# A change to a kernel

A Trainium2 kernel in Tile for eight cores. Each change is traced through the code before it is run; then its result is given, and at the end why.

## The inputs

From the reference program:

~~~python
D_MODEL = 2048
BATCH = 1
SEQ = 256
DEPTH = 1
HEAD_DIM = 128
A_HEADS = 8
DIL_PATTERNS = ((128, 1), (512, 4), (2048, 16))
B_Q_HEADS = 8
B_KV_HEADS = 2
GRID_W = 64
ROPE_THETA = 10000.0
Q_BLOCK = 128
NORM_EPS = 1e-6
PEER_HEADS = 8
PEER_N_KEYS = 128
PEER_N_EXPERTS = PEER_N_KEYS * PEER_N_KEYS
PEER_QUERY_DIM = 256
PEER_TOPK = 16
TOKEN_BLOCK = 128
A_WIDTH = A_HEADS * HEAD_DIM
B_Q_WIDTH = B_Q_HEADS * HEAD_DIM
B_KV_WIDTH = B_KV_HEADS * HEAD_DIM
MIX_WIDTH = A_WIDTH + B_Q_WIDTH
IN_COLS = 3 * A_WIDTH + B_Q_WIDTH + 2 * B_KV_WIDTH
kernel_name = "hybrid_dilated_gqa_peer_encoder"
_drawn_inputs = setup_float32
def setup_float32(seed: int = 0) -> dict:
    key = jax.random.key(0)
    ks = jax.random.split(key, 12)
    f32 = jnp.float32
    x = jax.random.normal(ks[0], (BATCH, SEQ, D_MODEL), f32)
    norm1_g = 1.0 + 0.02 * jax.random.normal(ks[1], (DEPTH, D_MODEL), f32)
    w_in = jax.random.normal(ks[2], (DEPTH, D_MODEL, IN_COLS), f32) * D_MODEL ** -0.5
    q_norm_g = 1.0 + 0.02 * jax.random.normal(ks[3], (DEPTH, HEAD_DIM), f32)
    k_norm_g = 1.0 + 0.02 * jax.random.normal(ks[4], (DEPTH, HEAD_DIM), f32)
    w_out = jax.random.normal(ks[5], (DEPTH, MIX_WIDTH, D_MODEL), f32) * MIX_WIDTH ** -0.5
    norm2_g = 1.0 + 0.02 * jax.random.normal(ks[6], (DEPTH, D_MODEL), f32)
    peer_w_query = jax.random.normal(ks[7], (DEPTH, D_MODEL, PEER_HEADS * PEER_QUERY_DIM), f32) * D_MODEL ** -0.5
    peer_sub_keys = jax.random.normal(ks[8], (DEPTH, PEER_HEADS, 2, PEER_N_KEYS, PEER_QUERY_DIM // 2), f32) * (PEER_QUERY_DIM // 2) ** -0.5
    peer_u = jax.random.normal(ks[9], (DEPTH, PEER_N_EXPERTS, D_MODEL), f32) * D_MODEL ** -0.5
    peer_v = jax.random.normal(ks[10], (DEPTH, PEER_N_EXPERTS, D_MODEL), f32) * PEER_HEADS ** -0.5
    final_norm_g = 1.0 + 0.02 * jax.random.normal(ks[11], (D_MODEL,), f32)
    return {"x": x, "norm1_g": norm1_g, "w_in": w_in, "q_norm_g": q_norm_g,
            "k_norm_g": k_norm_g, "w_out": w_out, "norm2_g": norm2_g,
            "peer_w_query": peer_w_query, "peer_sub_keys": peer_sub_keys,
            "peer_u": peer_u, "peer_v": peer_v, "final_norm_g": final_norm_g}
def setup_float32(seed=0):
    import zlib
    import numpy as np
    out = dict(_drawn_inputs(seed))
    spreads = {}
    factors = {'norm1_g': 3.409,
     'q_norm_g': 7.441,
     'k_norm_g': 8.0,
     'final_norm_g': 8.462,
     'norm2_g': 7.006}
    for name, (base, spread) in spreads.items():
        noise = np.random.default_rng([zlib.crc32(name.encode()), seed]).standard_normal(out[name].shape)
        drawn = base * np.exp(spread * noise) if base else spread * noise
        out[name] = __import__('jax').numpy.asarray(drawn.astype(out[name].dtype))
    for name, factor in factors.items():
        out[name] = (out[name] * factor).astype(out[name].dtype)
    return out
def setup_inputs():
    return {k: jnp.asarray(v).astype(jnp.bfloat16) for k, v in setup_float32(0).items()}
~~~

## The kernel

This version passes the check below. Parts that the changes do not touch are left out, as marked.

~~~python
import math
import ml_dtypes
import numpy as np
import concourse.bass as bass
from concourse import mybir
BF = mybir.dt.bfloat16
F32 = mybir.dt.float32
I32 = mybir.dt.int32
U32 = mybir.dt.uint32
FR = mybir.dt.float32r
A = mybir.AluOpType
AF = mybir.ActivationFunctionType
AX = mybir.AxisListType
G = [list(range(8))]
KB = 1024
EPS = 1e-6
SC = 128 ** -0.5
def input_shard_spec():
    return {
        "peer_u": (None, ("core_a", "core_b", "hbm"), None),
        "peer_v": (None, ("core_a", "core_b", "hbm"), None),
    }
def _consts():
    i = np.arange(128)
    ident = np.eye(128)
    iota = np.tile(i[None, :], (128, 1))
# ... lines 27 to 40 left out
    bias = np.stack([lm - 2.0 ** -(h + 1.0) * d for h in range(8)])
    bhi = bias.astype(ml_dtypes.bfloat16)
    bias = np.concatenate([bhi, (bias - bhi.astype(np.float64)).astype(ml_dtypes.bfloat16)], axis=2)
# ... lines 44 to 47 left out
    codes = np.tile(np.array(codes, dtype=np.int32)[None, :], (128, 1))
    return cb, rope, np.ascontiguousarray(bias), np.ascontiguousarray(codes)
SEG = ((0, 1, 16), (1, 2, 8), (2, 4, 5), (4, 8, 3), (8, 16, 1))
MAN = {mybir.EngineType.PE, mybir.EngineType.DVE, mybir.EngineType.Activation}
NC = sum((b - a) * n for a, b, n in SEG)
def exchange(tc, out, in_, stream=None, **kw):
    with tc.collective(replica_groups=G, shared_outs=[out], sems=1, stream=stream) as cc:
        (r,) = cc.sems
        n = cc.remote_dma_broadcast_einops(out, in_, remote_sem=r, **kw)
        cc.wait_inc(r, n, acquire=[out])
def kernel(tc, ins, outs):
# ... lines 59 to 66 left out
    with tc.sbuf_pool(name="big", bufs=1) as big, tc.sbuf_pool(name="sm", bufs=1) as sm, tc.psum_pool(name="ps", bufs=8) as pp:
        def ps(shape=(128, 512), dt=F32):
            return pp.tile(list(shape), dt, name="ps", tag="ps")
        def at(kb, shape, dt, name):
            return big.tile(list(shape), dt, name=name, offset=int(kb * KB))
        def st(shape, dt, name):
            return sm.tile(list(shape), dt, name=name)
        UT = [at(4 * i, [128, 8, 128, 2], BF, f"ut{i}") for i in range(16)]
# ... lines 75 to 94 left out
        bias = at(26, [128, 2, 384], BF, "bias")
# ... lines 96 to 103 left out
        def dep(x, y, sync=True):
            c = mybir.DependencyClass.Sync if sync else mybir.DependencyClass.NoSync
            tc.add_manual_dep(x.ins, y.ins.name, mybir.DependencyInfo(c, mybir.DependencyReason.DATA), reason="order")
# ... lines 107 to 116 left out
        def load_w(w, c0):
            for h in range(4):
                nc.sync.dma_start(out=w[:, 4 * h:4 * h + 4], in_=wi[:, 4 * h:4 * h + 4, bass.ds(pid * 128 + c0, 128)])
# ... lines 120 to 126 left out
        def load_late(g):
            def wva_(h):
                dep(nc.sync.dma_start(out=wva[:, 4 * h:4 * h + 4], in_=wi[:, 4 * h:4 * h + 4, bass.ds(pid * 128 + 2048, 128)]), g)
            dep(nc.sync.dma_start(out=bias[:], in_=bias_d[bass.ds(pid, 1)].rearrange("a p (h c) -> (a p) h c", h=2)), g)
            for h in (0, 2, 1, 3):
                wva_(h)
            wov = ins["w_out"][0].rearrange("(a R p) c -> p a R c", a=2, R=8)
            for a in (0, 1):
                for h in range(2):
                    dep(nc.sync.dma_start(out=wo[:, a, 4 * h:4 * h + 4], in_=wov[:, a, 4 * h:4 * h + 4, bass.ds(pid * 256, 256)]), g)
        def load_wq(qs, g):
            wqv = ins["peer_w_query"][0].rearrange("(R q i j) c -> R q i j c", R=8, q=8, i=16)
            for q in qs:
                d = nc.sync.dma_start(out=wq[:, q], in_=wqv[:, q, :, :, bass.ds(pid * 256, 256)])
                if g is not None:
                    dep(d, g)
        def load_skn(g):
            dep(nc.sync.dma_start(out=skn[:], in_=ins["peer_sub_keys"][0, bass.ds(pid, 1)].rearrange("a c n d -> n (a c) d")), g)
        def load_cb(g):
            dep(nc.sync.dma_start(out=cb[:, 1:7], in_=cbv[:, 1:7]), g)
            dep(nc.sync.dma_start(out=codes[:], in_=codes_d[:]), g)
        def load_u(i, gate=None):
            u = at(64 + 4 * i, [128, 4, 512], BF, f"u{i}")
            ul = ins["peer_u"][0, 128 * i:128 * i + 128].rearrange("(c el) (a f) -> el a c f", el=32, a=4)
            for a in range(4):
                d = nc.sync.dma_start(out=u[32 * a:32 * a + 32], in_=ul[:, a])
                if gate is not None:
                    dep(d, gate)
            return u
        def trans_u(i, u):
            uu = u[:].rearrange("p c f -> p (c f)").bitcast(U32).rearrange("p (c b q i) -> p q c b i", c=4, b=2, q=8)
            nc.vector.transpose(out=UT[i][:].rearrange("p q e j -> p (q e j)").bitcast(U32).rearrange("p (q c e) -> p q c e", q=8, c=4), in_=uu)
        us = []
# ... lines 160 to 173 left out
        def warm(n, src=None):
            p = ps()
            for _ in range(n):
                if src is None:
                    nc.tensor.matmul(p[:], lhsT=wz[:, 0:128], rhs=wz[:], start=True, stop=True)
                else:
                    nc.tensor.matmul(p[:, 0:256], lhsT=wzs[:], rhs=src, start=True, stop=True)
        rops = {}
        def rstd_of(ms, name, w=2, eps=True):
            if eps:
                m = st([ms.shape[0], w], F32, name + "m")
                nc.gpsimd.tensor_scalar(out=m[:], in0=ms, scalar1=EPS, scalar2=None, op0=A.add)
                ms = m[:]
            r = st([ms.shape[0], w], F32, name)
            rops[name] = nc.gpsimd.tensor_tensor(out=r[:], in0=ms, in1=nhalf[0:ms.shape[0], 0:w], op=A.pow)
            return r
        def diag(col, name):
            dg = at(24, [128, 2, 128], F32, name + "d") if name == "r1b" else st([128, 2, 128], F32, name + "d")
            for t in range(2):
                nc.vector.tensor_scalar(out=dg[:, t], in0=idf[:], scalar1=col[:, t:t + 1], scalar2=None, op0=A.mult)
            return dg
        def rowcast(col, name, dg):
            p = ps() if name == "r1b" else pr2
            nc.tensor.matmul(p[:, 0:256], lhsT=ones[:], rhs=dg[:].rearrange("p t n -> p (t n)"), start=True, stop=True)
            r = at(42, [128, 256], F32, name) if name == "r1b" else st([128, 256], F32, name)
            nc.scalar.copy(out=r[:], in_=p[:, 0:256])
            return r
# ... lines 201 to 204 left out
        dm = st([128, 4], F32, "dm")
        pkq = ps((128, 2, 192))
        def conv(dst, src, h):
            nc.vector.tensor_copy(out=dst[:, 4 * h:4 * h + 4], in_=src[:, 4 * h:4 * h + 4])
        with tc.manual_schedule(engines=MAN):
# ... lines 210 to 232 left out
            for h in range(4):
                conv(wkq[:, :, 64:192], wqb, h)
                for k in range(4 * h, 4 * h + 4):
                    for t in range(2):
                        nc.tensor.matmul(pkq[:, t], lhsT=xf[:, k, 128 * t:128 * t + 128], rhs=wkq[:, k], start=k == 0 and t == 0, stop=k == 15, skip_group_check=True)
            for t in range(2):
                nc.scalar.activation(out=(sqj if t else sqk)[:], in_=xt[t][:], func=AF.Square, scale=2048 ** -0.5, accum_out=ss1[:, t:t + 1])
            nc.scalar.copy(out=kvs[:], in_=pkq[:, :, 0:64])
            r1 = rstd_of(ss1[:], "r1")
        for t in range(2):
            nc.gpsimd.tensor_copy(out=xs[:, t], in_=xt[t][:, bass.ds(pid * 256, 256)])
        exchange(tc, kvr[:], kvs[:], stream="kv", repeat="R p a f -> S p R a f")
        def mktab(tab, g, after=None):
            o = nc.gpsimd.tensor_tensor(out=tab[:, 0], in0=rope[:, 0], in1=g[:].unsqueeze(1).to_broadcast([128, 2, 128]), op=A.mult)
            if after is not None:
                dep(o, after)
            for e in range(2):
                o = nc.gpsimd.tensor_tensor(out=tab[:, 1, :, e::2], in0=rope[:, 1, :, e::2], in1=g[:, 1 - e::2].unsqueeze(1).to_broadcast([128, 2, 64]), op=A.mult)
                if after is not None:
                    dep(o, after)
        mktab(tq, gq)
        def hd_pass(p, w, k0=0, k1=16):
            for k in range(k0, k1):
                nc.tensor.matmul(p[:, 0:256], lhsT=w[:, k], rhs=xf[:, k], start=k == 0, stop=k == 15)
# ... lines 257 to 259 left out
        def rope_src(i):
            if i == 0:
                return pkq[:, :, 64:192].rearrange("p t (s f) -> p t s f", s=2)
            return kvr[:, bass.ds(b4, 2)].rearrange("p s t f -> p t s f")
        def sv(a):
            return a.rearrange("p t (s f) -> p t s f", s=2)
        def rope_sq(i):
            q = rope_src(i)
            ssq = st([128, 2], F32, f"ssq{i}")
            for t in range(2):
                nc.scalar.activation(out=sqs[:].rearrange("p (s f) -> p s f", s=2), in_=q[:, t], func=AF.Square, scale=r1[:, t:t + 1], accum_out=ssq[:, t:t + 1])
            m = st([128, 2], F32, f"rn{i}m")
            nc.gpsimd.tensor_scalar(out=m[:], in0=ssq[:], scalar1=1.0 / 128, scalar2=EPS, op0=A.mult, op1=A.add)
            return rstd_of(m[:], f"rn{i}", 2, False)
        def rope_a(i, tab):
            q = rope_src(i)
            rop2 = at(16 + i, [128, 2, 128], F32, f"rop2{i}")
            for e in range(2):
                nc.vector.tensor_tensor(out=sv(rop2[:])[:, :, :, e::2], in0=q[:, :, :, 1 - e::2], in1=sv(tab[:, 1])[:, :, :, e::2], op=A.mult)
            return rop2
        def rope_b1(i, tab):
            ropd = at(18 + i, [128, 2, 128], F32, f"ropd{i}")
            nc.vector.tensor_tensor(out=sv(ropd[:]), in0=rope_src(i), in1=sv(tab[:, 0]), op=A.mult)
            return ropd
        def rope_b(i, tab, rop2):
            ropd = at(18 + i, [128, 2, 128], F32, f"ropd{i}")
            nc.vector.tensor_tensor(out=sv(ropd[:]), in0=rope_src(i), in1=sv(tab[:, 0]), op=A.mult)
            nc.vector.tensor_tensor(out=ropd[:], in0=ropd[:], in1=rop2[:], op=A.add)
            return ropd
        def rope_fin(i, ropd, rn):
            for t in range(2):
                if i:
                    nc.vector.tensor_scalar(out=ropd[:, t], in0=ropd[:, t], scalar1=rn[:, t:t + 1], scalar2=r1[:, t:t + 1], op0=A.mult, op1=A.mult)
                else:
                    nc.scalar.activation(out=ropd[:, t], in_=ropd[:, t], func=AF.Copy, scale=rn[:, t:t + 1])
        def rope_tr(i, ropd, p=None):
            p = p or ps()
            for t in range(2):
                nc.tensor.transpose(p[:, 128 * t:128 * t + 128], ropd[:, t], idf[:])
            qt = at(22 + i, [128, 256], FR, f"bT{i}")
            if i:
                nc.scalar.copy(out=qt[:], in_=p[:, 0:256])
            else:
                nc.scalar.activation(out=qt[:], in_=p[:, 0:256], func=AF.Copy, scale=SC)
            qkT[i] = qt
        mixr = []
# ... lines 306 to 310 left out
        with tc.manual_schedule(engines=MAN):
# ... lines 312 to 319 left out
            dg1 = diag(r1, "r1b")
            gdg = nc.vector.tensor_copy(out=dm[:, 0:1], in_=r1[:, 0:1])
            load_late(gdg)
            conv(wkf, wka, 3)
            hd_pass(pka, wkf, 12, 16)
            rd0 = rope_b(0, tq, rp0)
            rr0 = st([128, 2], F32, "rr0")
            rops["rr0"] = nc.gpsimd.tensor_tensor(out=rr0[:], in0=rn0[:], in1=r1[:], op=A.mult)
            mktab(tk, gk, rops["rr0"])
            g2f = st([128, 2], F32, "g2f")
            dep(nc.gpsimd.tensor_copy(out=g2f[:], in_=g2c[:]), rops["rr0"])
            rope_fin(0, rd0, rr0)
            pqa = ps()
            r1b = rowcast(r1, "r1b", dg1)
            for h in range(3):
                conv(wqf, wqa, h)
                hd_pass(pqa, wqf, 4 * h, 4 * h + 4)
            nc.scalar.copy(out=xhi[:, 0:4], in_=xf[:, 0:4])
            nc.vector.scalar_tensor_tensor(out=kaT[:], in0=pka[:, 0:256], scalar=SC, in1=r1b[:], op0=A.mult, op1=A.mult)
            dep(nc.gpsimd.tensor_copy(out=xhi[:, 8:12], in_=xf[:, 8:12]), rops["rr0"])
            conv(wqf, wqa, 3)
            hd_pass(pqa, wqf, 12, 16)
            rn1 = rope_sq(1)
            rope_tr(0, rd0)
            dep(nc.gpsimd.tensor_copy(out=xhi[:, 12:16], in_=xf[:, 12:16]), rops["rn1"])
            for t in range(2):
                dep(nc.gpsimd.tensor_scalar(out=vb[:, t].rearrange("p (s f) -> p s f", s=2), in0=kvr[:, bass.ds(b4 + 2, 2), t], scalar1=r1[:, t:t + 1], scalar2=None, op0=A.mult), rops["rn1"])
            nc.scalar.copy(out=xhi[:, 4:8], in_=xf[:, 4:8])
            rp1 = rope_a(1, tk)
            rd1 = rope_b1(1, tk)
            nc.vector.tensor_tensor(out=qaT[:], in0=pqa[:, 0:256], in1=r1b[:], op=A.mult)
            nc.vector.tensor_tensor(out=rd1[:], in0=rd1[:], in1=rp1[:], op=A.add)
            sA = [ps(), ps()]
            sB = [ps(), ps()]
            pk1 = ps()
            pva = [ps(), ps()]
            def va_pass(h):
                for t in range(2):
                    for k in range(4 * h, 4 * h + 4):
                        nc.tensor.matmul(pva[t][:, 0:128], lhsT=xhi[:, k, 128 * t:128 * t + 128], rhs=wva[:, k], start=k == 0, stop=k == 15)
            for t in range(2):
                for h in range(2):
                    nc.tensor.matmul(sA[t][:, 0:256], lhsT=idb, rhs=bias[:, h, 128 - 128 * t:384 - 128 * t], start=h == 0, stop=False)
            mx = st([128, 2, 2], F32, "mx")
            smx = st([128, 2, 2], F32, "smx")
            rc = st([128, 2, 2], F32, "rc")
            pe = [[at(58 + a + 0.5 * t, [128, 256], BF, f"pe{a}{t}") for t in range(2)] for a in range(2)]
            def smax(a, sc_):
                for t in range(2):
                    nc.vector.tensor_reduce(out=mx[:, a, t:t + 1], in_=sc_[t][:, 0:256], axis=AX.X, op=A.max, negate=True)
            def sexp(a, sc_):
                for t in range(2):
                    nc.scalar.activation(out=pe[a][t][:], in_=sc_[t][:, 0:256], func=AF.Exp, bias=mx[:, a, t:t + 1], scale=1.0, accum_out=smx[:, a, t:t + 1])
            def soft2(a, ts=(0, 1)):
                for t in ts:
                    nc.vector.reciprocal(out=rc[:, a, t:t + 1], in_=smx[:, a, t:t + 1])
                    nc.vector.tensor_scalar(out=pe[a][t][:], in0=pe[a][t][:], scalar1=rc[:, a, t:t + 1], scalar2=None, op0=A.mult)
            def ptr(a, t):
                p = ps((128, 2, 128), BF)
                for kt in range(2):
                    nc.tensor.transpose(p[:, kt], pe[a][t][:, 128 * kt:128 * kt + 128], idb)
                pT = at(60 + a + 0.5 * t, [128, 2, 128], BF, f"pT{a}{t}")
                (nc.scalar.copy if a and not t else nc.vector.tensor_copy)(out=pT[:], in_=p[:])
                return pT
            mr = [[None, None], [None, None]]
            def pv(a, t, pT, v):
                o = ps()
                for kt in range(2):
                    nc.tensor.matmul(o[:, 0:128], lhsT=v[:, kt], rhs=pT[:, kt], start=kt == 0, stop=kt == 1)
                mo = st([128, 128], BF, f"mo{a}{t}")
                g = (nc.vector.tensor_copy if a and t else nc.scalar.copy)(out=mo[:], in_=o[:, 0:128])
                mr[a][t] = at(128 + 4 * a + 2 * t, [128, 8, 128], BF, f"mr{a}{t}")
                exchange(tc, mr[a][t][:], mo[:], stream=f"m{a}{t}", repeat="R p t -> S p R t")
                return g
            for t in range(2):
                nc.tensor.matmul(sA[t][:, 0:256], lhsT=qaT[:, 128 * t:128 * t + 128], rhs=kaT[:], start=False, stop=True)
            va_pass(0)
            rope_fin(1, rd1, rn1)
# ... lines 398 to 406 left out
            va_pass(3)
            soft2(0)
            for t in range(2):
                nc.scalar.activation(out=va[:, t], in_=pva[t][:, 0:128], func=AF.Copy, scale=r1[:, t:t + 1])
            pTA = [ptr(0, 0), ptr(0, 1)]
            soft2(1)
            gate0 = pv(0, 0, pTA[0], va)
            gate1 = pv(0, 1, pTA[1], va)
            pT10 = ptr(1, 0)
            pT11 = ptr(1, 1)
            pv(1, 0, pT10, vb)
            gate1 = pv(1, 1, pT11, vb)
        load_wq(range(1), None)
        load_wq(range(1, 3), gate0)
        load_wq(range(3, 8), gate1)
        load_skn(gate1)
        iotai = st([128, 128], I32, "iotai")
        nc.gpsimd.iota(iotai[:], pattern=[[1, 128]], base=0, channel_multiplier=0)
        msk = st([128, 3], I32, "msk")
        for c, v in enumerate((-128, -256, 127)):
            nc.gpsimd.iota(msk[:, c:c + 1], pattern=[[0, 1]], base=v, channel_multiplier=0)
        m15 = st([128, 2], I32, "m15")
        for c, v in enumerate((240, 15)):
            nc.gpsimd.iota(m15[:, c:c + 1], pattern=[[0, 1]], base=v, channel_multiplier=0)
        iok = st([128, 2, 16, 16], BF, "iok")
        for c, v in enumerate((16, 1)):
            nc.gpsimd.iota(iok[:, c], pattern=[[v, 16], [0, 16]], base=0, channel_multiplier=0, allow_small_or_imprecise_dtypes=True)
        fgb = at(176, [128, 256], BF, "fgb")
        x1b = st([128, 2, 256], BF, "x1b")
        x1q = at(60, [128, 2, 256], BF, "x1q")
        hT = at(144, [128, 16, 256], BF, "hT")
        ohA = at(128, [128, 4, 128, 8], BF, "ohA")
        ohB = at(152, [128, 4, 128, 8], BF, "ohB")
        io8 = at(52, [128, 128, 8], BF, "io8")
        dep(nc.gpsimd.iota(io8[:], pattern=[[1, 128], [0, 8]], base=0, channel_multiplier=0, allow_small_or_imprecise_dtypes=True), gate1)
        gr_ = [at(136 + 4 * h, [128, 8, 16, 16], BF, f"grr{h}") for h in range(2)]
        gsth = [at(160 + 4 * h, [128, 8, 16, 16], BF, f"gst{h}") for h in range(2)]
        hh = [at(28 + 4 * h, [128, 16, 128], BF, f"hh{h}") for h in range(2)]
        V = [None] * 16
        def trans(i):
            trans_u(i, us[i])
        x1s = at(177, [128, 8, 2, 256], BF, "x1s")
        NRAW = 4
        def mm(i, p, q0, q1):
            for q in range(q0, q1):
                for j in range(2):
                    if i >= NRAW:
                        nc.tensor.matmul(p[:, 0:256], lhsT=UT[i][:, q, :, j], rhs=x1s[:, q, j], start=(q == 0 and j == 0), stop=(q == 7 and j == 1))
                        continue
                    for t in range(2):
                        nc.tensor.matmul(p[:, 128 * t:128 * t + 128], lhsT=UT[i][:, q, :, j], rhs=x1t[t][j][:, q], start=(q == 0 and j == 0 and t == 0), stop=(q == 7 and j == 1), skip_group_check=True)
        def evac(i, p, r2b):
            if i < NRAW:
                nc.scalar.activation(out=hT[:, i], in_=act[:, i], func=AF.Gelu_apprx_tanh)
            else:
                nc.scalar.activation(out=hT[:, i], in_=p[:, 0:256], func=AF.Gelu_apprx_tanh)
        def chunk(i, r2b):
            p = ps()
            mm(i, p, 0, 8)
            evac(i, p, r2b)
        with tc.manual_schedule(engines=MAN):
            px = [[ps(), ps()], [ps(), ps()]]
            wos = wo[:].rearrange("p a R (m j) -> p a R j m", j=2)
            xsv = xs[:].rearrange("p t (m j) -> p t j m", j=2)
            for t in range(2):
                for j in range(2):
                    nc.tensor.matmul(px[t][j][:, 0:128], lhsT=xsv[:, t, j], rhs=idb, start=True, stop=False)
            for t in range(2):
                for j in range(2):
                    for R in range(8):
                        nc.tensor.matmul(px[t][j][:, 0:128], lhsT=wos[:, 0, R, j], rhs=mr[0][t][:, R], start=False, stop=False)
            x1gs = [st([128, 2, 128], BF, f"x1g{t}") for t in range(2)]
            for t in range(2):
                for j in range(2):
                    for R in range(8):
                        nc.tensor.matmul(px[t][j][:, 0:128], lhsT=wos[:, 1, R, j], rhs=mr[1][t][:, R], start=False, stop=R == 7)
                    if j == 0:
                        gate = nc.vector.tensor_scalar(out=x1gs[t][:, 0], in0=px[t][0][:, 0:128], scalar1=g2f[:, 0:1], scalar2=None, op0=A.mult)
                        gx = gate
                    else:
                        gate = nc.scalar.activation(out=x1gs[t][:, 1], in_=px[t][1][:, 0:128], func=AF.Copy, scale=g2f[:, 1:2])
                    exchange(tc, x1t[t][j][:], x1gs[t][:, j], stream=f"x1{t}{j}", repeat="R (x i) t -> S (R i) x t", sizes=dict(i=16))
                for j in range(2):
                    nc.scalar.activation(out=x1q[:, j, 128 * t:128 * t + 128], in_=px[t][j][:, 0:128], func=AF.Square, scale=2048 ** -0.5)
            p = ps()
            for t in range(2):
                for j in range(2):
                    nc.tensor.matmul(p[:, t:t + 1], lhsT=x1q[:, j, 128 * t:128 * t + 128], rhs=onb[:], start=j == 0, stop=j == 1)
            ss2p = st([128, 2], F32, "ss2p")
            gate = nc.vector.tensor_scalar(out=ss2p[:], in0=p[:, 0:2], scalar1=EPS / 8, scalar2=None, op0=A.add)
            ss2r = st([128, 8, 2], F32, "ss2r")
            exchange(tc, ss2r[:], ss2p[:], stream="ss", repeat="R p t -> S p R t")
            us += [load_u(0, gate), load_u(1, gate)]
            for t in range(2):
                for j in range(2):
                    nc.scalar.copy(out=x1b[:, j, 128 * t:128 * t + 128], in_=px[t][j][:, 0:128])
            x1r = st([128, 8, 2, 32], BF, "x1r")
            exchange(tc, x1r[:], x1b[:], stream="xr", rearrange="R m j (S t) -> S m R j t")
            us += [load_u(i, gate) for i in range(2, 5)]
            load_cb(gate)
            us += [load_u(i, gate) for i in range(5, 14)]
            ss2 = st([128, 2], F32, "ss2")
            nc.vector.tensor_reduce(out=ss2[:], in_=ss2r[:].rearrange("p R t -> p t R"), axis=AX.X, op=A.add)
            r2 = rstd_of(ss2[:], "r2", 2, False)
            dg2 = diag(r2, "r2b")
            trans(0)
            qTb = at(132, [128, 2, 256], BF, "qTb")
            pq = [ps(), ps()]
            def query(t, j):
                sl = slice(128 * t, 128 * t + 128)
                for c in range(2):
                    for q in range(8):
                        nc.tensor.matmul(pq[c][:, sl], lhsT=wq[:, q, j, 128 * c:128 * c + 128], rhs=x1t[t][j][:, q], start=(q == 0 and j == 0), stop=(q == 7 and j == 1))
                    if t == 1 and j == 1:
                        nc.scalar.copy(out=qTb[:, c], in_=pq[c][:, 0:256])
            query(0, 0)
            query(0, 1)
            query(1, 0)
            skp = ps((128, 2, 128), BF)
            skT = st([128, 2, 128], BF, "skT")
            for c in range(2):
                nc.tensor.transpose(skp[:, c], skn[:, c], idb)
            nc.scalar.copy(out=skT[:], in_=skp[:])
            query(1, 1)
            trans(1)
            pr2 = ps()
            pc = [ps() for _ in range(4)]
            r2b = rowcast(r2, "r2b", dg2)
            p = ps()
            for t in range(2):
# ... lines 537 to 540 left out
            nc.vector.scalar_tensor_tensor(out=sci[:], in0=p[:].bitcast(I32).rearrange("p (a n) -> p a n", a=4), scalar=msk[:, 0:1], in1=iotai[:].unsqueeze(1).to_broadcast([128, 4, 128]), op0=A.bitwise_and, op1=A.bitwise_or)
            mm(0, pc[0], 0, 8)
            for q in range(0, 8, 4):
                for j in range(2):
                    for t in range(2):
                        nc.gpsimd.tensor_tensor(out=x1s[:, q:q + 4, j, 128 * t:128 * t + 128], in0=x1t[t][j][:, q:q + 4], in1=r2b[:, 128 * t:128 * t + 128].unsqueeze(1).to_broadcast([128, 4, 128]), op=A.mult)
            mm(1, pc[1], 0, 8)
            top = st([128, 2, 2, 16], F32, "top")
            scr = st([128, 4, 128], F32, "scr")
            tc4 = [(t, c) for t in range(2) for c in range(2)]
            for t, c in tc4:
                nc.vector.max(out=top[:, t, c, 0:8], in_=sc[:, 2 * t + c])
            trans(2)
            mm(2, pc[2], 0, 8)
            for t, c in tc4:
                nc.vector.match_replace(out=scr[:, 2 * t + c], in_to_replace=top[:, t, c, 0:8], in_values=sc[:, 2 * t + c], imm_value=-3e38)
            trans(3)
            mm(3, pc[3], 0, 8)
            act = at(152, [128, 4, 256], F32, "act")
            for i in range(4):
                nc.scalar.copy(out=act[:, i], in_=pc[i][:, 0:256])
                nc.gpsimd.tensor_tensor(out=act[:, i], in0=act[:, i], in1=r2b[:], op=A.mult)
            x1c = st([128, 2, 32, 8], BF, "x1c")
            for j in range(2):
                nc.gpsimd.tensor_copy(out=x1c[:, j], in_=x1r[:, :, j].rearrange("p c t -> p t c"))
            for t, c in tc4:
                nc.vector.max(out=top[:, t, c, 8:16], in_=scr[:, 2 * t + c])
            trans(4)
            idxi = st([128, 2, 2, 16], I32, "idxi")
            nc.vector.tensor_tensor(out=idxi[:].rearrange("p t c n -> p (t c n)"), in0=top[:].bitcast(I32).rearrange("p t c n -> p (t c n)"), in1=msk[:, 2:3].to_broadcast([128, 64]), op=A.bitwise_and)
            idr = at(54, [128, 2, 2, 16, 16], BF, "idr")
            for c in range(2):
                nc.scalar.copy(out=idr[:, c], in_=idxi[:, :, c].unsqueeze(3).to_broadcast([128, 2, 16, 16]))
            cand = st([128, 2, NC], F32, "cand")
            o = 0
            for a0, a1, nq in SEG:
                na = a1 - a0
                nc.vector.tensor_tensor(
                    out=cand[:, :, o:o + na * nq].rearrange("p t (a b) -> p t a b", a=na),
                    in0=top[:, :, 0, a0:a1].unsqueeze(3).to_broadcast([128, 2, na, nq]),
                    in1=top[:, :, 1, 0:nq].unsqueeze(2).to_broadcast([128, 2, na, nq]), op=A.add)
                o += na * nq
            ci = cand[:].bitcast(I32)
            nc.vector.scalar_tensor_tensor(out=ci, in0=ci, scalar=msk[:, 1:2], in1=codes[:].unsqueeze(1).to_broadcast([128, 2, NC]), op0=A.bitwise_and, op1=A.bitwise_or)
            best = st([128, 2, 16], F32, "best")
            for t in range(2):
                nc.vector.max(out=best[:, t, 0:8], in_=cand[:, t])
            nbm = st([128, 2], F32, "nbm")
            nc.vector.scalar_tensor_tensor(out=nbm[:], in0=best[:, :, 0], scalar=-1.0, in1=r2[:], op0=A.mult, op1=A.mult)
            for t in range(2):
                nc.vector.match_replace(out=scr[:, t, 0:NC], in_to_replace=best[:, t, 0:8], in_values=cand[:, t], imm_value=-3e38)
            for t in range(2):
                nc.vector.max(out=best[:, t, 8:16], in_=scr[:, t, 0:NC])
            gz = st([128, 2], F32, "gz")
            ge = st([128, 2, 16], F32, "ge")
            nc.scalar.activation(out=gz[:, 0:1], in_=nhalf[:, 0:1], func=AF.Exp)
            for t in range(2):
                nc.scalar.activation(out=ge[:, t], in_=best[:, t], func=AF.Exp, bias=nbm[:, t:t + 1], scale=r2[:, t:t + 1], accum_out=gz[:, t:t + 1])
            trans(5)
            pqi = st([128, 2, 2, 16], I32, "pqi")
            pqf = st([128, 2, 2, 16], BF, "pqf")
            for c in range(2):
                nc.vector.tensor_tensor(out=pqi[:, c], in0=best[:].bitcast(I32), in1=m15[:, c:c + 1].unsqueeze(2).to_broadcast([128, 2, 16]), op=A.bitwise_and)
            nc.vector.tensor_copy(out=pqf[:], in_=pqi[:])
            L = st([128, 2, 48], F32, "L")
            eq = at(130, [128, 2, 2, 16, 16], BF, "eq")
            trans(6)
            for c in range(2):
                nc.vector.tensor_tensor(out=eq[:, c], in0=pqf[:, c].unsqueeze(2).to_broadcast([128, 2, 16, 16]), in1=iok[:, c].unsqueeze(1).to_broadcast([128, 2, 16, 16]), op=A.is_equal)
            eqf = eq[:].rearrange("p c t a k -> p (c t a k)")
            nc.vector.tensor_tensor(out=eqf, in0=eqf, in1=idr[:].rearrange("p c t a k -> p (c t a k)"), op=A.mult)
            trans(7)
            eq4 = eq[:].rearrange("p c t a k -> p (c t) (a k)")
            for w in (128, 64, 32):
                nc.vector.tensor_tensor(out=eq4[:, :, 0:w], in0=eq4[:, :, 0:w], in1=eq4[:, :, w:2 * w], op=A.add)
            nc.vector.tensor_tensor(out=L[:].rearrange("p t (a k) -> p a t k", a=3)[:, 0:2], in0=eq[:, :, :, 0], in1=eq[:, :, :, 1], op=A.add)
            gr = st([128, 2], F32, "gr")
            nc.vector.reciprocal(out=gr[:], in_=gz[:])
            for t in range(2):
                nc.vector.tensor_scalar(out=L[:, t, 32:48], in0=ge[:, t], scalar1=gr[:, t:t + 1], scalar2=None, op0=A.mult)
            chunk(4, r2b)
            for i in range(4):
                evac(i, None, r2b)
            chunk(5, r2b)
            chunk(6, r2b)
            p7 = ps()
            mm(7, p7, 0, 4)
            p = ps()
            for t in range(2):
                nc.tensor.transpose(p[0:48, 128 * t:128 * t + 128], L[:, t], idf[:])
            LT = at(134, [48, 256], F32, "LT")
            gate2 = nc.scalar.copy(out=LT[:], in_=p[0:48, 0:256])
            mm(7, p7, 4, 8)
            evac(7, p7, r2b)
            Lr = st([128, 3, 32], F32, "Lr")
            exchange(tc, Lr[:], LT[:], stream="L", rearrange="R (a j) (S t) -> S (R j) a t", sizes=dict(a=3))
            us += [load_u(i, gate2) for i in range(14, 16)]
            trans(8)
            for i in range(16):
                V[i] = at(64 + 4 * i, [128, 2048], BF, f"v{i}")
            def load_v(i, h, g):
                d = nc.sync.dma_start(out=V[i][:, 1024 * h:1024 * h + 1024], in_=ins["peer_v"][0, 128 * i:128 * i + 128, 1024 * h:1024 * h + 1024])
                if g is not None:
                    dep(d, g)
            nLr = st([128, 2, 32], F32, "nLr")
            nc.gpsimd.tensor_scalar(out=nLr[:], in0=Lr[:, 1:3], scalar1=-1.0, scalar2=None, op0=A.mult)
            Lb = st([128, 3, 32], BF, "Lb")
            nc.vector.tensor_copy(out=Lb[:], in_=Lr[:])
            def onehots(b):
                sl = slice(8 * b, 8 * b + 8)
                nc.vector.tensor_tensor(out=ohA[:, b], in0=io8[:], in1=Lb[:, 0, sl].unsqueeze(1).to_broadcast([128, 128, 8]), op=A.is_equal)
                nc.vector.tensor_tensor(out=ohB[:, b, :, 4:8], in0=io8[:, :, 4:8], in1=Lb[:, 1, 8 * b + 4:8 * b + 8].unsqueeze(1).to_broadcast([128, 128, 4]), op=A.is_equal)
                nc.vector.tensor_tensor(out=ohB[:, b, :, 4:8], in0=ohB[:, b, :, 4:8], in1=Lb[:, 2, 8 * b + 4:8 * b + 8].unsqueeze(1).to_broadcast([128, 128, 4]), op=A.mult)
                for k in range(4):
                    t = 8 * b + k
                    if k < 2:
                        ab = sm.tile([128, 128], BF, name="ab", bufs=2)
                        nc.scalar.activation(out=ab[:], in_=cb[:, 1], func=AF.Abs, bias=nLr[:, 0, t:t + 1])
                        nc.scalar.activation(out=ohB[:, b, :, k], in_=ab[:], func=AF.Relu, bias=Lr[:, 2, t:t + 1], scale=nLr[:, 1, t:t + 1])
                    else:
                        nc.gpsimd.tensor_scalar(out=ohB[:, b, :, k], in0=cb[:, 1], scalar1=Lr[:, 1, t:t + 1], scalar2=Lr[:, 2, t:t + 1], op0=A.is_equal, op1=A.mult)
            def gmm(b):
                for u in range(2):
                    p = ps((128, 4, 128))
                    for t in range(4):
                        nc.tensor.matmul(p[:, t], lhsT=ohB[:, b, :, 4 * u + t], rhs=ohA[:, b, :, 4 * u + t], start=True, stop=True)
                    t0 = 8 * (b % 2) + 4 * u
                    gg = nc.scalar.copy(out=gsth[b // 2][:].rearrange("p s i t -> p t s i")[:, t0:t0 + 4], in_=p[:].rearrange("p t (s i) -> p t s i", s=8))
                if b % 2:
                    exchange(tc, gr_[b // 2][:], gsth[b // 2][:], stream=f"G{b // 2}", rearrange="R p S i t -> S p R i t")
                return gg
            trans(9)
            onehots(0)
            chunk(8, r2b)
            trans(10)
            onehots(1)
            chunk(9, r2b)
            gmm(0)
            trans(11)
            onehots(2)
            chunk(10, r2b)
            gate3 = gmm(1)
            trans(12)
            onehots(3)
            chunk(11, r2b)
            gmm(2)
            chunk(12, r2b)
            gmm(3)
            for i in range(13, 16):
                trans(i)
            for i in range(13, 16):
                chunk(i, r2b)
            for i in range(16):
                load_v(i, 0, gate2)
            dfg = nc.sync.dma_start(out=fgb[:], in_=ins["final_norm_g"][:].rearrange("(c f) -> c f", c=8).partition_broadcast(16))
            dep(dfg, gate2)
            for i in range(16):
                load_v(i, 1, gate3)
            T = (16, 8, 8)
            T0 = (0, 16, 24)
            part0 = [at(20 + 2 * g, [128, 8, 16, 8], BF, f"part0{g}") for g in range(2)]
            part12 = [at(24 + 2 * g, [128, 2, 8, 8, 8], BF, f"part12{g}") for g in range(2)]
            part = [part0, [p[:, 0] for p in part12], [p[:, 1] for p in part12]]
            pr = [[at((12, 16, 18)[h] + T[h] / 8 * g, [128, 8, T[h], 8], BF, f"pr{h}{g}") for g in range(2)] for h in range(3)]
            y = [ps(), ps(), ps()]
            mkf = at(36, [128, 128], F32, "mkf")
            nc.vector.tensor_copy(out=mkf[:], in_=cb[:, 2])
            yss = st([128, 3], F32, "yss")
            yr = [at(4 * h, [8 * T[h], 8, 256], BF, f"yr{h}") for h in range(3)]
            def hmul(h):
                for i in range(16):
                    o = hh[h][:, i]
                    o = o.rearrange("p (R t) -> p R t", R=8) if h == 0 else o.rearrange("p (a R t) -> p R a t", a=2, R=8)
                    a0, a1 = hT[:, i].rearrange("p (R t) -> p R t", R=8)[:, :, 16 * h:16 * h + 16], gr_[h][:, :, i]
                    if h:
                        a0, a1 = a0.rearrange("p R (a t) -> p R a t", a=2), a1.rearrange("p R (a t) -> p R a t", a=2)
                    nc.vector.tensor_tensor(out=o, in0=a0, in1=a1, op=A.mult)
            po0 = [part0[g][:].rearrange("p s t c -> p c (s t)") for g in range(2)]
            po3 = [part12[g][:].rearrange("p a s t c -> p c (a s t)") for g in range(2)]
            po = [po0, [p[:, :, 0:64] for p in po3], [p[:, :, 64:128] for p in po3], po3]
            def vmm(h, g, c0):
                n = 64 if h in (1, 2) else 128
                hx = hh[0] if h == 0 else hh[1]
                b0 = 64 if h == 2 else 0
                p = ps((128, 2, n))
                for c in range(2):
                    d0 = 256 * (c0 + c) + 128 * g
                    for i in range(16):
                        nc.tensor.matmul(p[:, c], lhsT=V[i][:, d0:d0 + 128], rhs=hx[:, i, b0:b0 + n], start=i == 0, stop=i == 15)
                e = nc.scalar.copy if (c0 // 2) % 2 else nc.vector.tensor_copy
                e(out=po[h][g][:, c0:c0 + 2], in_=p[:])
            def send(h, g):
                src = part0[g][:] if h == 0 else part[h][g]
                exchange(tc, pr[h][g][:], src, stream=f"p{g}", rearrange="R p S t c -> S p R t c")
            def ysum(h, g):
                yo = y[h][0:8 * T[h], 128 * g:128 * g + 128]
                for j in range(2):
                    nc.tensor.matmul(yo, lhsT=x1c[:, j, T0[h]:T0[h] + T[h]].rearrange("p t c -> p (t c)"), rhs=cb[:, 3 + 2 * g + j], start=j == 0, stop=False)
                for R in range(8):
                    nc.tensor.matmul(yo, lhsT=pr[h][g][:, R].rearrange("p t c -> p (t c)"), rhs=idb, start=False, stop=R == 7)
            def fin1(h):
                n = 8 * T[h]
                ysq = at(37 + h, [128, 256], F32, f"ysq{h}")
                nc.scalar.activation(out=ysq[0:n], in_=y[h][0:n, 0:256], func=AF.Square, scale=2048 ** -0.5, accum_out=yss[0:n, h:h + 1])
            def fin2(h):
                n = 8 * T[h]
                p = ps()
                nc.tensor.matmul(p[0:n, 0:1], lhsT=mkf[0:n, 0:n], rhs=yss[0:n, h:h + 1], start=True, stop=True)
                yt = st([n, 1], F32, f"yt{h}")
                nc.vector.tensor_scalar(out=yt[:], in0=p[0:n, 0:1], scalar1=EPS, scalar2=None, op0=A.add)
                r3 = rstd_of(yt[:], f"r3{h}", 1, False)
                yo = at(40 + 0.5 * h, [n, 256], BF, f"yo{h}")
                nc.vector.scalar_tensor_tensor(out=yo[:], in0=y[h][0:n, 0:256], scalar=r3[:, 0:1], in1=fgb[0:n], op0=A.mult, op1=A.mult)
                exchange(tc, yr[h][:], yo[:], stream="y", repeat="R p f -> S p R f")
            hmul(0)
            for g in range(2):
                for c0 in (0, 2):
                    vmm(0, g, c0)
            hmul(1)
            for g in range(2):
                for c0 in (0, 2):
                    vmm(3, g, c0)
            for g in range(2):
                for c0 in (4, 6):
                    vmm(0, g, c0)
                send(0, g)
            for c0 in (4, 6):
                vmm(1, 0, c0)
# ... lines 769 to 794 left out
~~~

## The check

Each version is built for the chip and then run in the instruction-level simulator with its race detector on. The run must end, and the outputs must be finite and agree with the reference within bounds. A version can fail by a data race, a semaphore race, a deadlock, NaN or inf, wrong values, a read of memory that it has not written, or a refusal by the build. The simulator fills memory that was never written with NaN and refuses most reads of bytes that still belong to an earlier tile. Tile gives a tile its slot at its first write; tiles of one tag take their slots in the order in which the code first writes them, while other ready work may be reordered; a deadlock over slots is found when the kernel is built.

## Change 1, to the kernel above

~~~diff
--- before.py
+++ after.py
@@ -419,7 +419,6 @@
         load_wq(range(1), None)
         load_wq(range(1, 3), gate0)
         load_wq(range(3, 8), gate1)
-        load_skn(gate1)
         iotai = st([128, 128], I32, "iotai")
         nc.gpsimd.iota(iotai[:], pattern=[[1, 128]], base=0, channel_multiplier=0)
         msk = st([128, 3], I32, "msk")
@@ -482,9 +481,10 @@
                         nc.tensor.matmul(px[t][j][:, 0:128], lhsT=wos[:, 1, R, j], rhs=mr[1][t][:, R], start=False, stop=R == 7)
                     if j == 0:
                         gate = nc.vector.tensor_scalar(out=x1gs[t][:, 0], in0=px[t][0][:, 0:128], scalar1=g2f[:, 0:1], scalar2=None, op0=A.mult)
-                        gx = gate
                     else:
                         gate = nc.scalar.activation(out=x1gs[t][:, 1], in_=px[t][1][:, 0:128], func=AF.Copy, scale=g2f[:, 1:2])
+                    if t == 0 and j == 1:
+                        us += [load_u(0, gate)]
                     exchange(tc, x1t[t][j][:], x1gs[t][:, j], stream=f"x1{t}{j}", repeat="R (x i) t -> S (R i) x t", sizes=dict(i=16))
                 for j in range(2):
                     nc.scalar.activation(out=x1q[:, j, 128 * t:128 * t + 128], in_=px[t][j][:, 0:128], func=AF.Square, scale=2048 ** -0.5)
@@ -496,12 +496,8 @@
             gate = nc.vector.tensor_scalar(out=ss2p[:], in0=p[:, 0:2], scalar1=EPS / 8, scalar2=None, op0=A.add)
             ss2r = st([128, 8, 2], F32, "ss2r")
             exchange(tc, ss2r[:], ss2p[:], stream="ss", repeat="R p t -> S p R t")
-            us += [load_u(0, gate), load_u(1, gate)]
-            for t in range(2):
-                for j in range(2):
-                    nc.scalar.copy(out=x1b[:, j, 128 * t:128 * t + 128], in_=px[t][j][:, 0:128])
-            x1r = st([128, 8, 2, 32], BF, "x1r")
-            exchange(tc, x1r[:], x1b[:], stream="xr", rearrange="R m j (S t) -> S m R j t")
+            load_skn(gate)
+            us += [load_u(1, gate)]
             us += [load_u(i, gate) for i in range(2, 5)]
             load_cb(gate)
             us += [load_u(i, gate) for i in range(5, 14)]
@@ -510,6 +506,11 @@
             r2 = rstd_of(ss2[:], "r2", 2, False)
             dg2 = diag(r2, "r2b")
             trans(0)
+            for t in range(2):
+                for j in range(2):
+                    dep(nc.scalar.copy(out=x1b[:, j, 128 * t:128 * t + 128], in_=px[t][j][:, 0:128]), rops["r2"])
+            x1r = st([128, 8, 2, 32], BF, "x1r")
+            exchange(tc, x1r[:], x1b[:], stream="xr", rearrange="R m j (S t) -> S m R j t")
             qTb = at(132, [128, 2, 256], BF, "qTb")
             pq = [ps(), ps()]
             def query(t, j):
@@ -582,6 +583,7 @@
                 o += na * nq
             ci = cand[:].bitcast(I32)
             nc.vector.scalar_tensor_tensor(out=ci, in0=ci, scalar=msk[:, 1:2], in1=codes[:].unsqueeze(1).to_broadcast([128, 2, NC]), op0=A.bitwise_and, op1=A.bitwise_or)
+            trans(5)
             best = st([128, 2, 16], F32, "best")
             for t in range(2):
                 nc.vector.max(out=best[:, t, 0:8], in_=cand[:, t])
@@ -596,7 +598,7 @@
             nc.scalar.activation(out=gz[:, 0:1], in_=nhalf[:, 0:1], func=AF.Exp)
             for t in range(2):
                 nc.scalar.activation(out=ge[:, t], in_=best[:, t], func=AF.Exp, bias=nbm[:, t:t + 1], scale=r2[:, t:t + 1], accum_out=gz[:, t:t + 1])
-            trans(5)
+            trans(6)
             pqi = st([128, 2, 2, 16], I32, "pqi")
             pqf = st([128, 2, 2, 16], BF, "pqf")
             for c in range(2):
@@ -604,15 +606,16 @@
             nc.vector.tensor_copy(out=pqf[:], in_=pqi[:])
             L = st([128, 2, 48], F32, "L")
             eq = at(130, [128, 2, 2, 16, 16], BF, "eq")
-            trans(6)
             for c in range(2):
                 nc.vector.tensor_tensor(out=eq[:, c], in0=pqf[:, c].unsqueeze(2).to_broadcast([128, 2, 16, 16]), in1=iok[:, c].unsqueeze(1).to_broadcast([128, 2, 16, 16]), op=A.is_equal)
+            trans(7)
             eqf = eq[:].rearrange("p c t a k -> p (c t a k)")
             nc.vector.tensor_tensor(out=eqf, in0=eqf, in1=idr[:].rearrange("p c t a k -> p (c t a k)"), op=A.mult)
-            trans(7)
             eq4 = eq[:].rearrange("p c t a k -> p (c t) (a k)")
             for w in (128, 64, 32):
                 nc.vector.tensor_tensor(out=eq4[:, :, 0:w], in0=eq4[:, :, 0:w], in1=eq4[:, :, w:2 * w], op=A.add)
+                if w == 128:
+                    trans(8)
             nc.vector.tensor_tensor(out=L[:].rearrange("p t (a k) -> p a t k", a=3)[:, 0:2], in0=eq[:, :, :, 0], in1=eq[:, :, :, 1], op=A.add)
             gr = st([128, 2], F32, "gr")
             nc.vector.reciprocal(out=gr[:], in_=gz[:])
@@ -623,19 +626,21 @@
                 evac(i, None, r2b)
             chunk(5, r2b)
             chunk(6, r2b)
-            p7 = ps()
-            mm(7, p7, 0, 4)
+            chunk(7, r2b)
+            p8 = ps()
+            mm(8, p8, 0, 3)
             p = ps()
             for t in range(2):
                 nc.tensor.transpose(p[0:48, 128 * t:128 * t + 128], L[:, t], idf[:])
             LT = at(134, [48, 256], F32, "LT")
             gate2 = nc.scalar.copy(out=LT[:], in_=p[0:48, 0:256])
-            mm(7, p7, 4, 8)
-            evac(7, p7, r2b)
+            mm(8, p8, 3, 8)
+            evac(8, p8, r2b)
+            trans(9)
+            trans(10)
             Lr = st([128, 3, 32], F32, "Lr")
             exchange(tc, Lr[:], LT[:], stream="L", rearrange="R (a j) (S t) -> S (R j) a t", sizes=dict(a=3))
             us += [load_u(i, gate2) for i in range(14, 16)]
-            trans(8)
             for i in range(16):
                 V[i] = at(64 + 4 * i, [128, 2048], BF, f"v{i}")
             def load_v(i, h, g):
@@ -669,26 +674,25 @@
                 if b % 2:
                     exchange(tc, gr_[b // 2][:], gsth[b // 2][:], stream=f"G{b // 2}", rearrange="R p S i t -> S p R i t")
                 return gg
-            trans(9)
             onehots(0)
-            chunk(8, r2b)
-            trans(10)
+            chunk(9, r2b)
+            trans(11)
             onehots(1)
-            chunk(9, r2b)
+            chunk(10, r2b)
             gmm(0)
-            trans(11)
+            trans(12)
             onehots(2)
-            chunk(10, r2b)
+            chunk(11, r2b)
             gate3 = gmm(1)
-            trans(12)
             onehots(3)
-            chunk(11, r2b)
+            trans(13)
+            chunk(12, r2b)
             gmm(2)
-            chunk(12, r2b)
+            trans(14)
+            trans(15)
+            chunk(13, r2b)
             gmm(3)
-            for i in range(13, 16):
-                trans(i)
-            for i in range(13, 16):
+            for i in range(14, 16):
                 chunk(i, r2b)
             for i in range(16):
                 load_v(i, 0, gate2)
@@ -706,6 +710,9 @@
             mkf = at(36, [128, 128], F32, "mkf")
             nc.vector.tensor_copy(out=mkf[:], in_=cb[:, 2])
             yss = st([128, 3], F32, "yss")
+            epst = st([128, 1], F32, "epst")
+            nc.gpsimd.memset(epst[:], EPS)
+            nc.scalar.activation(out=dm[:, 0:1], in_=epst[:], func=AF.Sqrt)
             yr = [at(4 * h, [8 * T[h], 8, 256], BF, f"yr{h}") for h in range(3)]
             def hmul(h):
                 for i in range(16):
@@ -747,10 +754,10 @@
                 p = ps()
                 nc.tensor.matmul(p[0:n, 0:1], lhsT=mkf[0:n, 0:n], rhs=yss[0:n, h:h + 1], start=True, stop=True)
                 yt = st([n, 1], F32, f"yt{h}")
-                nc.vector.tensor_scalar(out=yt[:], in0=p[0:n, 0:1], scalar1=EPS, scalar2=None, op0=A.add)
-                r3 = rstd_of(yt[:], f"r3{h}", 1, False)
+                nc.scalar.activation(out=yt[:], in_=p[0:n, 0:1], func=AF.Sqrt, bias=epst[0:n, 0:1])
+                nc.vector.reciprocal(out=yt[:], in_=yt[:])
                 yo = at(40 + 0.5 * h, [n, 256], BF, f"yo{h}")
-                nc.vector.scalar_tensor_tensor(out=yo[:], in0=y[h][0:n, 0:256], scalar=r3[:, 0:1], in1=fgb[0:n], op0=A.mult, op1=A.mult)
+                nc.vector.scalar_tensor_tensor(out=yo[:], in0=y[h][0:n, 0:256], scalar=yt[:, 0:1], in1=fgb[0:n], op0=A.mult, op1=A.mult)
                 exchange(tc, yr[h][:], yo[:], stream="y", repeat="R p f -> S p R f")
             hmul(0)
             for g in range(2):
~~~

### Trace

1. Hunks in diff order.
 - `load_skn(gate1)` goes; `load_skn(gate)` now follows the "ss" exchange. Buffer `skn`.
 - `gx = gate` goes; `us += [load_u(0, gate)]` runs at t=0, j=1. Buffer u0, 64-68 KB of `big`.
 - The four `x1b` copies and the "xr" exchange move behind `trans(0)`, each copy with a `dep` on `rops["r2"]`. They read the four `px` PSUM tiles.
 - `trans(5)` to `trans(15)` move earlier; chunk 7 becomes whole and chunk 8 is split 0-3, 3-8 around the `L` transposes. Buffers UT5-UT15, `ps` slots.
 - `epst` is added, with a memset and a warming Sqrt into `dm`; `fin2` uses Sqrt plus reciprocal in place of `rstd_of`.

2. `skn`. Its reader is `nc.tensor.transpose(skp[:, c], skn[:, c], idb)`, written after query(1, 0). The load is still written before it, so the read follows the DMA through Tile's tracking. The new gate is the `ss2p` operation, which needs only `p`, and that comes from `x1q`. Nothing on that path needs `skn`. No cycle forms.

3. u0 early. At t=0, j=1, `gate` is the ACT activation just issued. `us` becomes [u0]; later come u1, then 2-4, 5-13 and finally 14-15, so index equals chunk number. Could the load land on live bytes? Of the printed tiles, `pT` and `x1q` lie inside 60-62 KB, and u0 starts at 64. The offsets of `wo`, `wq` and `xs` are in left-out lines 75-94 and 96-103. If one of them covered 64-68, Tile would release that tile only after all its accessors, so the DMA would wait; the t=1 matmuls need `wo`, `mr` and `px`, none of which comes from u0, so that wait would end. The first reader is `trans(0)`, well after.

4. `gx`. No printed line reads it. Lines 537-540 and 769-794 are left out; the printed text gives no use.

5. `x1b` and PSUM slots. Tiles in first-write order are px×4, p (sums), pq×2 and skp, which makes 8. The ninth is `pr2`, written by `rowcast(r2, ...)`. Can it be stuck behind `px`, now held longer? The sum tile `p` is freed by the `ss2p` read. After that the score `p` and pc[0..3] need five more slots. These come from px (freed by the `x1b` copies), skp (by the `skT` copy) and pq (by the `qTb` copies). ACT order is the x1q squares, four x1b copies, skT copy, qTb copies, r2b copy. The x1b copies wait on r2, and r2 needs `ss2r`, from an exchange sent before any of this. The queries and the `skn` transposes on PE need only `x1t`, `wq`, `skn`, `idb` and slots among the first eight. DVE runs ss2, then `dg2` (waits r2), then `trans(0)`. No wait points back to a slot. Bank sharing is not raised either, as two live PSUM tiles have separate banks.

6. `dep(nc.scalar.copy(...), rops["r2"])`. `rstd_of` sets `rops[name]` with name "r2" on the line before `dg2`, so the key exists. The instruction is a GpSimd `pow` on SBUF operands. The edge runs from an earlier instruction to a later one.

7. "xr". `x1b` is written in four quarters (j 0-1, t 0-1), then sent. Reader `x1c` on GpSimd is written after `act`. Writer and name are unchanged, and the exchange is still before the read. Every core runs the same order, and the stream and its semaphore stay the same.

8. Transposes and overlays. UT[i] spans 4i to 4i+4 KB.
 - UT5 20-24 covers bT at 22-24 and ropd; both were consumed in the first block.
 - UT6 24-28 covers `bias` (26-27.5) and the r1b diagonal, also finished.
 - UT10 40-44 covers r1b at 42, finished.
 - UT13 52-56 covers `io8` (52-54) and `idr` (54-56). Does any reader remain after the moved `trans(13)`? `io8` is read by `onehots(0..3)`, only on DVE, and the new order is `onehots(3)` and then `trans(13)`. `idr` is read by the `eqf` multiply, far earlier. The boundary lands just behind the last reader.
 - UT14 56-60 and UT15 60-64 cover `pe`, `pT` and `x1q`, all finished.

9. Indices of `us`. The transposes through `trans(10)` come before u14 and u15 are appended, and `us` has 14 entries there. `trans(14)` and `trans(15)` follow the append. Every chunk has its transpose first: chunk(7) after `trans(7)`, mm(8) after `trans(8)` (inside the `w == 128` trip, taken once), chunk(9) after `trans(9)`, chunk(10) after `trans(10)`, chunk(12) after `trans(12)`, chunk(13) to (15) after `trans(15)`.

10. Split of chunk 8. mm(8, p8, 0, 3) starts at q=0, j=0; mm(8, p8, 3, 8) ends with stop at q=7, j=1. The transposes between them go to another tile `p`, another bank, so `first_mm` there clears no bits of p8. The Trainium skill's PSUM page limits that clearing to the written bank's 2 KiB. Could `p` fail to get a slot? p4 to p7 are released by ACT evacuations, in order, so at most a few are live. evac(8) takes i ≥ 4 and writes hT[:, 8] from p8. The ACT order `LT` copy, then evac(8), matches the PE order.

11. `LT`, `ohA`, `V`. `LT` (134-135) lies under `ohA` (128-136); `onehots(0)` is still written after the "L" exchange. `trans(9)` and `trans(10)` now sit before that exchange in text, but they touch UT and u only. `V` loads stay behind all transposes of the same 64-128 KB area.

12. onehots and gmm. gmm(0) follows onehots(0) and (1), gmm(1) follows onehots(2), gmm(2) and gmm(3) follow onehots(3). On PE, chunk(13) precedes gmm(3); it waits for u14/u15 through DVE order only, and those loads wait on `gate2`, long past. `gate3` still comes from gmm(1).

13. `epst` and Sqrt. GpSimd memset writes all 128 rows of an SBUF tile; ACT reads them through Tile's tracking. `dm[:, 0:1]` is only a scratch target there. In `fin2`, n is 128, 64, 64. ACT reads PSUM p[0:n, 0:1] with a per-partition fp32 bias, and writes SBUF `yt`; reciprocal then runs on DVE in place at [n, 1]. Is the formula the same? Before, it was (p + EPS)^-0.5; now 1/sqrt(p + EPS), p a sum of squares, hence positive. The ScalarE page gives measured Sqrt error of 58 ULP on [1,2), harmless before a bf16 output; it also recommends Sqrt and a VectorE reciprocal over Rsqrt. `yt` is fully written before `scalar=yt[:, 0:1]` reads it. Removing `r3{h}` drops three small tiles, and one 4-byte column is added, so space does not grow noticeably.

14. Weighing. No printed line yields a fault. The riskiest new access is `trans(13)` over `io8` and `idr`, closed by its place right after `onehots(3)`; second is the longer life of `px`, closed by the x1b copies standing ahead of the skT, qTb and r2b copies on ACT. Residual risk is the hidden offsets in lines 75-94 under u0 and UT8-UT12. The forecast is that the version passes.

Verdict before the run: it passes the check (chance of passing: 87 in 100).

### Result

The version passed the check.

## Why change 1 passed

A near version deadlocked:

~~~text
concourse.bass_interp.DeadlockException: Deadlock detected!
Tile ut13_123 (needed by I-1410, InstStreamTranspose from kernel.py::158) is waiting for a slot of tag 'offset=53248 bytes=4096 bufs=1 align_bytes=32' of pool 'big' (bufs=1); live tiles on the bytes of that tag's free slots: io8_635.
Tile v13_1285 (needed by I-1538, InstDMACopy from kernel.py::647) is waiting for a slot of tag 'offset=118784 bytes=4096 bufs=1 align_bytes=32' of pool 'big' (bufs=1); all of that tag's slots are held by u13_829.
[cut]
~~~

From that version to this one:

~~~diff
--- before.py
+++ after.py
@@ -685,6 +685,6 @@
             chunk(11, r2b)
             gate3 = gmm(1)
+            onehots(3)
             trans(13)
-            onehots(3)
             chunk(12, r2b)
             gmm(2)
@@ -756,6 +756,7 @@
                 yt = st([n, 1], F32, f"yt{h}")
                 nc.scalar.activation(out=yt[:], in_=p[0:n, 0:1], func=AF.Sqrt, bias=epst[0:n, 0:1])
+                nc.vector.reciprocal(out=yt[:], in_=yt[:])
                 yo = at(40 + 0.5 * h, [n, 256], BF, f"yo{h}")
-                nc.vector.scalar_tensor_tensor(out=yo[:], in0=y[h][0:n, 0:256], scalar=yt[:, 0:1], in1=fgb[0:n], op0=A.divide, op1=A.mult)
+                nc.vector.scalar_tensor_tensor(out=yo[:], in0=y[h][0:n, 0:256], scalar=yt[:, 0:1], in1=fgb[0:n], op0=A.mult, op1=A.mult)
                 exchange(tc, yr[h][:], yo[:], stream="y", repeat="R p f -> S p R f")
             hmul(0)
~~~

The place most easily broken is the position of `trans(13)`. `UT[13]` starts at 4 × 13 = 52 KB and is 4 KB long. It covers `io8` (52 to 54 KB) and `idr` (54 to 56 KB). Every `onehots(b)` reads `io8` on VectorE, and the last is `onehots(3)`. The block is `tc.manual_schedule(engines=MAN)`, with VectorE in `MAN`, so VectorE keeps the written order.

The passing version writes `onehots(3)` and then `trans(13)`, so `io8` has no reader left when `UT[13]` needs its bytes. The near version wrote them the other way. Its message says that `ut13_123`, needed by the `InstStreamTranspose` I-1410, waits for the slot at offset 53248, which is 52 KB, with `io8_635` live there. The release of `io8` needs `onehots(3)`, which stood behind that transpose on the same engine. That is the cycle.

The second waiter follows from the first. `v13_1285` at 118784 (116 KB) waits for `u13_829`, which `trans(13)` has yet to read.

The deciding rule comes from the code's offsets and written order together with the message: a tile gets its bytes only when the accessors of the tile there are done. The build stopped at this cycle, so the near version's `op0=A.divide` was not run.

On a chip. No chip run of this version is shown, and a pass in the simulator leaves that open.

The trace in hindsight. The forecast was right. Step 8 decided it: it asked whether `io8` has a reader after the moved `trans(13)` and closed on `onehots(3)` standing first.

Step 8 is false in "UT5 20-24 covers bT at 22-24 and ropd": `ropd` is at `18 + i`, 1 KB each, so 18 to 20 KB, under `UT[4]`. Its words "both were consumed in the first block" are false too: `rope_tr(0, rd0)`, which reads `ropd` and writes `bT`, stands in the third `tc.manual_schedule` block.

Step 12 is false in "it waits for u14/u15 through DVE order only": `chunk(13)` reads `UT[13]`, made from u13 before `trans(14)` and `trans(15)`, so it needs neither.

Step 3 left open the left-out offsets under u0, and step 4 the left-out uses of `gx`. The pass settles both for the simulator.

To carry over. When a transpose or other write into a fixed-offset tile moves earlier on an engine with a manual schedule, list every tile first written earlier on the same bytes and check that its last use on that engine, and any work on that engine that its uses on other engines wait for, is written before the moved line.
